# A change to a kernel

A Trainium2 kernel in Tile for eight cores. Each change is traced through the code before it is run; then its result is given, and at the end why.

## The inputs

From the reference program:

~~~python
D_MODEL = 1024
BATCH = 1
SEQ = 1024
DEPTH = 1
CONV_DIM = D_MODEL
CONV_KERNEL = 31
POOL_DIM = D_MODEL
POOL_WINDOWS = (2, 4, 8, 16)
N_POOL_GROUPS = len(POOL_WINDOWS)
POOL_GROUP_DIM = POOL_DIM // N_POOL_GROUPS
POOL_OUT_GROUP_DIM = D_MODEL // N_POOL_GROUPS
D_FF = 2816
FFN_KERNEL = 3
IN_COLS = 2 * CONV_DIM + POOL_DIM + 2 * D_MODEL
EPS = 1e-6
kernel_name = "hybrid_gated_conformer_pool_block"
_drawn_inputs = setup_float32
def setup_float32(seed: int = 0) -> dict:
    key = jax.random.key(0)
    ks = jax.random.split(key, 20)
    f32 = jnp.float32
    nrm = lambda k, shape: jax.random.normal(k, shape, f32)
    L, D = DEPTH, D_MODEL
    return {
        "x": nrm(ks[0], (BATCH, SEQ, D)),
        "w_in": nrm(ks[1], (L, D, IN_COLS)) * D ** -0.5,
        "b_in": nrm(ks[2], (L, IN_COLS)) * 0.02,
        "conv_dw_w": nrm(ks[3], (L, CONV_KERNEL, CONV_DIM)) * CONV_KERNEL ** -0.5,
        "conv_dw_b": nrm(ks[4], (L, CONV_DIM)) * 0.02,
        "conv_ln_g": 1.0 + 0.05 * nrm(ks[5], (L, CONV_DIM)),
        "conv_ln_b": 0.02 * nrm(ks[6], (L, CONV_DIM)),
        "conv_w_out": nrm(ks[7], (L, CONV_DIM, D)) * CONV_DIM ** -0.5,
        "pool_w": nrm(ks[8], (L, N_POOL_GROUPS, POOL_GROUP_DIM, POOL_OUT_GROUP_DIM)) * POOL_GROUP_DIM ** -0.5,
        "pool_scale": 1.0 + 0.05 * nrm(ks[9], (L, D)),
        "mix_w_out": nrm(ks[10], (L, D, D)) * D ** -0.5,
        "norm_mix": 1.0 + 0.05 * nrm(ks[11], (L, D)),
        "ffn_w_up": nrm(ks[12], (L, D, 2 * D_FF)) * D ** -0.5,
        "ffn_dw_w": nrm(ks[13], (L, FFN_KERNEL, 2 * D_FF)) * FFN_KERNEL ** -0.5,
        "ffn_dw_b": nrm(ks[14], (L, 2 * D_FF)) * 0.02,
        "ffn_w_down": nrm(ks[15], (L, D_FF, D)) * D_FF ** -0.5,
        "norm_ffn": 1.0 + 0.05 * nrm(ks[16], (L, D)),
        "norm_final": 1.0 + 0.05 * nrm(ks[17], (D,)),
    }
def setup_float32(seed=0):
    import zlib
    import numpy as np
    out = dict(_drawn_inputs(seed))
    spreads = {}
    factors = {'b_in': 6.445,
     'conv_dw_b': 4.413,
     'conv_ln_g': 2.858,
     'conv_ln_b': 8.0,
     'ffn_dw_b': 4.066,
     'pool_scale': 3.492,
     'norm_ffn': 2.711}
    for name, (base, spread) in spreads.items():
        noise = np.random.default_rng([zlib.crc32(name.encode()), seed]).standard_normal(out[name].shape)
        drawn = base * np.exp(spread * noise) if base else spread * noise
        out[name] = __import__('jax').numpy.asarray(drawn.astype(out[name].dtype))
    for name, factor in factors.items():
        out[name] = (out[name] * factor).astype(out[name].dtype)
    return out
def setup_inputs():
    return {k: jnp.asarray(v).astype(jnp.bfloat16) for k, v in setup_float32(0).items()}
~~~

## The kernel

This version passes the check below. Parts that the changes do not touch are left out, as marked.

~~~python
import concourse.bass as bass
from concourse import mybir
from concourse.libnrt import CoreAddress, get_dma_mask_from_physical, logical_to_physical_core_id
BF = mybir.dt.bfloat16
F32 = mybir.dt.float32
ACT = mybir.ActivationFunctionType
ALU = mybir.AluOpType
ENG = mybir.EngineType
GROUPS = [list(range(8))]
EPS = 1e-6
T = 1024
D = 1024
KW = 31
NS = 36
FM = 256
FX = 384
F0X = 2048
XS = 640
F = 2816
KG = [(0,), (1,), (2, 3), (4, 5), (6, 7)]
XG = [[(0, 4), (1, 5), (2, 6, 3, 7)], [(0, 4, 1, 5), (2, 6, 3, 7)]]
XI = [{k: (g, ks.index(k)) for g, ks in enumerate(gs) for k in ks} for gs in XG]
XK = [0, 4, 1, 5, 2, 6, 3, 7]
KI = {k: (g, ks.index(k)) for g, ks in enumerate(KG) for k in ks}
MESH = ("core_a", "core_b", "hbm")
def input_shard_spec():
    return {
        "conv_dw_w": (None, None, MESH),
        "conv_dw_b": (None, MESH),
    }
def kernel(tc, ins, outs):
    with (
        tc.sbuf_pool(name="sb", bufs=1) as sb,
        tc.sbuf_pool(name="wk", bufs=2) as wk,
        tc.manual_schedule(),
    ):
        steps = _body(tc, tc.nc, ins, outs[0], sb, wk)
        next(steps)
        with tc.psum_pool(name="ps", bufs=8) as psp:
            steps.send((psp, None))
        with tc.psum_pool(name="pacc", bufs=1) as pacc, tc.psum_pool(name="ps2", bufs=5) as psp:
            try:
                steps.send((psp, pacc))
            except StopIteration:
                pass
def _body(tc, nc, ins, out, sb, wk):
    psp, pacc = yield
    def bank(shape, name, dt=F32):
        return psp.tile(shape, dt, tag="ps", name=name)
    epsx = sb.tile([128, 2], F32, name="epsx")
    nc.vector.memset(epsx[:, 0:1], D * EPS)
    nc.vector.memset(epsx[:, 1:2], EPS)
    dum = sb.tile([128, 8], F32, name="dum")
    def preload(func, col, src=None):
        src = epsx[:, 0:1] if src is None else src
        p = src.shape[0]
        nc.scalar.activation(dum[0:p, col:col + 1], src, func, scale=0.0, bias=epsx[0:p, 0:1])
    xo = sb.tile([128, D], BF, name="xo")
    for arm in tc.SwitchCoreId([ENG.SP], n=128):
        rank = arm.logical % 8
        for a, b in ((0, XS), (XS, D)):
            nc.sync.dma_start(out=xo[:, a:b], in_=ins["x"][0, 128 * rank:128 * rank + 128, a:b])
    va0 = sb.tile([8, 128], BF, name="va0")
    nc.scalar.dma_start(out=va0[:], in_=ins["norm_mix"][0].rearrange("(k p) -> k p", p=128))
    cw = sb.tile([KW, 128], BF, name="cw")
    nc.scalar.dma_start(out=cw[:], in_=ins["conv_dw_w"][0])
    preload(ACT.Sqrt, 0)
    wz = sb.tile([128, 512], BF, name="wz")
    nc.vector.memset(wz[:], 0.0)
    def keep_warm(n, name):
        pw = bank([128, 512], name)
        for _ in range(n):
            nc.tensor.matmul(pw[:], lhsT=wz[:, 0:128], rhs=wz[:], start=True, stop=True)
    keep_warm(7, "ps_k0")
    pid_s = nc.sync.partition_id()
    par_s = pid_s % 2
    w_in = ins["w_in"][0].rearrange("(k p) n -> p k n", p=128)
    w_own = [sb.tile([128, 8, 128], BF, name=f"wown{j}") for j in range(3)]
    def load_w(j):
        nc.sync.dma_start(out=w_own[j][:], in_=w_in[:, :, bass.ds(pid_s * 128 + j * 1024, 128)])
    load_w(1)
    load_w(0)
    va1 = sb.tile([6, 128], BF, name="va1")
    b3 = ins["b_in"][0, 0:3072].rearrange("(j r p) -> j r p", r=8, p=128)
    b2 = ins["b_in"][0, 3072:5120].rearrange("(r j p) -> r j p", r=8, p=128)
    nc.sync.dma_start(out=va1[0:3, :], in_=b3[:, bass.ds(pid_s, 1), :].rearrange("j o p -> (j o) p"))
    nc.sync.dma_start(out=va1[3:5, :], in_=b2[bass.ds(pid_s, 1), :, :].rearrange("o j p -> (o j) p"))
    nc.sync.dma_start(out=va1[5:6, :], in_=ins["conv_dw_b"][:])
    ident = sb.tile([128, 128], BF, name="ident")
    nc.gpsimd.memset(ident[:], 0.0)
    nc.gpsimd.affine_select(
# ... lines 92 to 94 left out
    ident32 = sb.tile([128, 128], BF, name="ident32")
    nc.vector.tensor_scalar_mul(ident32[:], ident[:], 32.0)
    hT = [sb.tile([128, 8, len(ks), 128], BF, name=f"hT{g}", tag=f"hT{g}") for g, ks in enumerate(KG)]
    u_ph = sb.tile([128, 4, 256], BF, name="u_ph", tag="u_ph")
    u4 = sb.tile([128, 4, 264], BF, name="u4")
    nc.gpsimd.memset(u4[:, :, 0:8], 0.0)
    snd_p = sb.tile([128, 8, 2, 80], BF, name="snd_p")
    snd_u = sb.tile([128, 8, 128], BF, name="snd_u")
    snd_g = sb.tile([128, 8, 2, 128], BF, name="snd_g", tag="go1")
    rcv_p = sb.tile([128, 8, 2, 80], BF, name="rcv_p")
    rcv_u = sb.tile([128, 8, 128], BF, name="rcv_u")
    rcv_g = sb.tile([128, 8, 2, 128], BF, name="rcv_g", tag="pa1")
    nc.gpsimd.memset(snd_p[:, 0, 0, 0:16], 0.0)
    et = sb.tile([128, 4, NS, 32], BF, name="et", tag="et")
    va_t = sb.tile([128, 8], F32, name="va_t")
    va_b = sb.tile([128, 6], F32, name="va_b")
    def to_columns(dst, src, n):
        pt = bank([128, 64], "ps_t", BF)
        nc.tensor.transpose(pt[:, 0:n], src[0:n, :], ident[0:n, 0:n])
        nc.vector.tensor_copy(dst[:, 0:n], pt[:, 0:n])
    def norm_send(cc, src, ssum, rest, gcol, hs, dst, sems, nm, after=lambda: None):
        sr = sb.tile([128, 2], F32, name=f"sr{nm}")
        nc.scalar.activation(sr[:, 0:1], ssum, ACT.Sqrt, bias=rest)
        after()
        nc.vector.reciprocal(sr[:, 1:2], sr[:, 0:1])
        dt = sb.tile([128, 128], BF, name=f"diag{nm}")
        nc.vector.tensor_scalar_mul(dt[:], ident32[:], sr[:, 1:2])
        pss = []
        for ks in KG:
            ps = bank([128, 2, 128], "ps_x")
            for i, k in enumerate(ks):
                nc.tensor.matmul(
                    ps[:, i, :], lhsT=src[:, 128 * k:128 * k + 128], rhs=dt[:], start=True, stop=True
                )
            pss.append(ps)
        for g, ks in enumerate(KG):
            for i, k in enumerate(ks):
                if g % 2 == 0:
                    nc.vector.tensor_scalar_mul(hs[g][:, i, :], pss[g][:, i, :], gcol(k))
                else:
                    nc.scalar.activation(hs[g][:, i, :], pss[g][:, i, :], ACT.Copy, scale=gcol(k))
            cc.remote_dma_broadcast_einops(
                dst[g][:], hs[g][:], remote_sem=sems[g], repeat="R p k t -> S p R k t"
            )
        for g in range(len(KG)):
            cc.wait_inc(sems[g], 16, acquire=[dst[g][:]])
    def rhs_h(k, h):
        return hT[KI[k][0]][:, 4 * h:4 * h + 4, KI[k][1], :]
    def proj(lhs, h, name):
        ps = bank([128, 512], name)
        for k in range(8):
            nc.tensor.matmul(ps[:], lhsT=lhs(k), rhs=rhs_h(k, h), start=(k == 0), stop=(k == 7))
        return ps
    def uout(h, pg, pv):
        sg = wk.tile([128, 512], BF, name="sg", tag="sg")
        nc.scalar.activation(sg[:], pg[:], ACT.Sigmoid, bias=va_b[:, 1:2])
        nc.vector.scalar_tensor_tensor(
            out=u_ph[:, :, 128 * h:128 * h + 128].rearrange("p q m -> p m q"),
            in0=pv[:].rearrange("p (m q) -> p m q", q=4), scalar=va_b[:, 0:1],
            in1=sg[:].rearrange("p (m q) -> p m q", q=4), op0=ALU.add, op1=ALU.mult,
        )
    cwr = sb.tile([KW, 4, 4, 32], BF, name="cwr")
    rev = sb.tile([KW, 39], BF, name="rev")
# ... lines 158 to 162 left out
    mk = sb.tile([128, 32], BF, name="mk")
# ... lines 164 to 166 left out
    def build_taps():
        ps = bank([128, 4, 39], "ps_w")
        for g in range(4):
            nc.tensor.matmul(
                ps[:, g, :], lhsT=cwr[:, g, :, :].rearrange("k q c -> k (q c)"), rhs=rev[:],
                start=True, stop=True,
            )
        wt = sb.tile([128, 4, NS], F32, name="wt")
        for q in range(4):
            sl = slice(32 * q, 32 * q + 32)
            nc.vector.tensor_copy(wt[sl, :, :], ps[sl, :, 3 - q:39 - q])
        for g in range(4):
            nc.gpsimd.tensor_tensor(
                et[:, g, :, :], mk[:].unsqueeze(1).to_broadcast([128, NS, 32]),
                wt[:, g, :].unsqueeze(2).to_broadcast([128, NS, 32]), ALU.mult,
            )
    def shuffle_in(h):
        ps = bank([128, 4, 128], "ps_si")
        for g in range(4):
            for q in range(4):
                nc.tensor.matmul(
                    ps[32 * q:32 * q + 32, g, :], lhsT=ident[:, 32 * g:32 * g + 32],
                    rhs=u_ph[:, q, 128 * h:128 * h + 128], start=True, stop=True, skip_group_check=True,
                )
        nc.vector.tensor_copy(u4[:, 0:2, 8 + 128 * h:136 + 128 * h], ps[:, 0:2, :])
        nc.scalar.copy(u4[:, 2:4, 8 + 128 * h:136 + 128 * h], ps[:, 2:4, :])
    def conv(h):
        ps = bank([128, 4, 128], "ps_c")
        for g in range(4):
            for j in range(9):
                nc.tensor.matmul(
                    ps[:, g, :], lhsT=et[:, g, 4 * j:4 * j + 4, :].rearrange("p s c -> p (s c)"),
                    rhs=u4[:, g, 8 + 128 * h - j:136 + 128 * h - j], start=(j == 0), stop=(j == 8),
                )
        y4 = wk.tile([128, 4, 128], BF, name="y4", tag="y4")
        nc.vector.tensor_copy(y4[:, 0:2, :], ps[:, 0:2, :])
        nc.scalar.copy(y4[:, 2:4, :], ps[:, 2:4, :])
        return y4
    def shuffle_out(h, y4):
        ps = bank([128, 4, 128], "ps_so")
# ... lines 207 to 214 left out
        if h == 0:
            nc.vector.tensor_scalar_add(dst, src, va_b[:, 5:6])
        else:
            nc.scalar.activation(dst, src, ACT.Identity, bias=va_b[:, 5:6])
    sums = []
    sumt = sb.tile([128, 3200], F32, name="sumt", tag="sumt")
    rcv_pf = rcv_p[:].rearrange("p r x t -> p (r x) t")
    def pool_sum(g):
        prev = sums[g - 1] if g else rcv_pf
        sh = 1 << g
        n = 16 - 4 * g
        lo = 2 * sh - 1
        o = (0, 1280, 2240, 2880)[g]
        cur = sumt[:, o:o + n * 80].rearrange("p (n t) -> p n t", n=n)
        off = 0 if g == 0 else 4
        nc.gpsimd.tensor_tensor(
            cur[:, :, lo:80], prev[:, off:off + n, lo:80], prev[:, off:off + n, lo - sh:80 - sh], ALU.add
        )
        sums.append(cur)
    def pool_fix():
        for g in range(4):
            nc.gpsimd.tensor_tensor(
                sums[g][:, 0:3:2, 16:32], sums[g][:, 0:3:2, 16:32],
                cor[:, g, :].unsqueeze(1).to_broadcast([128, 2, 16]), ALU.mult
            )
    def pool_out(g):
        nc.vector.scalar_tensor_tensor(
            out=pooled[:, 2 * g:2 * g + 2, :].rearrange("p r (x t) -> p (r x) t", x=2),
            in0=sums[g][:, 0:4, 16:80], scalar=1.0 / (2 << g),
            in1=rcv_pf[:, 4 * g:4 * g + 4, 16:80], op0=ALU.mult, op1=ALU.subtract,
        )
    with tc.collective(
        replica_groups=GROUPS, shared_outs=[t[:] for t in hT] + [rcv_p[:], rcv_u[:], rcv_g[:]], sems=8
    ) as cc:
        to_columns(va_t, va0, 8)
        ss = sb.tile([128, 4], F32, name="ss")
        junk = wk.tile([128, D], BF, name="junk", tag="junk")
        nc.scalar.activation(junk[:, 0:XS], xo[:, 0:XS], ACT.Square, accum_out=ss[:, 0:1])
        nc.vector.scalar_tensor_tensor(
            out=junk[:, XS:D], in0=xo[:, XS:D], scalar=1.0, in1=xo[:, XS:D], op0=ALU.mult, op1=ALU.mult,
            accum_out=ss[:, 1:2],
        )
        nc.vector.tensor_scalar_add(ss[:, 2:3], ss[:, 1:2], D * EPS)
        hs0 = [sb.tile([128, len(ks), 128], BF, name=f"hsa{g}", tag=f"hs{g}") for g, ks in enumerate(KG)]
        norm_send(cc, xo, ss[:, 0:1], ss[:, 2:3], lambda k: va_t[:, k:k + 1], hs0, hT, cc.sems[0:5], "a")
        preload(ACT.Sigmoid, 1, hs0[3][:, 1, 0:1])
        identf = sb.tile([128, 128], F32, name="identf")
        nc.vector.tensor_copy(identf[:], ident[:])
        pairf = sb.tile([128, 128], F32, name="pairf")
        for i in range(2):
            nc.vector.tensor_tensor(pairf[:, 64 * i:64 * i + 64], identf[:, 0:64], identf[:, 64:128], ALU.add)
        onesm = sb.tile([128, 128], BF, name="onesm")
        nc.vector.memset(onesm[:], 1.0 / 1024.0)
        onesf = sb.tile([128, 128], F32, name="onesf")
        nc.vector.memset(onesf[:], 1.0)
        nhalf = sb.tile([128, 2], F32, name="nhalf")
        nc.vector.memset(nhalf[:], -0.5)
        corr = sb.tile([128, 8, 4, 16], F32, name="corr")
        io = sb.tile([128, 16], F32, name="io")
# ... lines 274 to 280 left out
        cor = sb.tile([128, 4, 16], F32, name="cor")
        nc.vector.tensor_copy(cor[:], corr[:, bass.ds(pid_v, 1), :, :].rearrange("p o g t -> p (o g) t"))
        hm4 = sb.tile([128, 4], F32, name="hm4")
        nc.vector.memset(hm4[:], 1.0)
        nc.vector.memset(hm4[:, 0:1], 0.0)
        hm = sb.tile([128, 2], F32, name="hm")
        nc.vector.tensor_copy(hm[:, 0:1], hm4[:, bass.ds(pid_v // 2, 1)])
        nc.vector.tensor_scalar(hm[:, 1:2], hm[:, 0:1], -1.0, 1.0, op0=ALU.mult, op1=ALU.add)
        nc.vector.tensor_copy(
            cwr[:], cw[:].rearrange("k (g c) -> k g c", g=4).unsqueeze(2).to_broadcast([KW, 4, 4, 32])
        )
        keep_warm(3, "ps_k1")
        pgv = [[bank([128, 512], "ps_gv") for h in range(2)] for j in range(2)]
        for k in range(8):
            for j in (1, 0):
                for h in range(2):
                    nc.tensor.matmul(
                        pgv[j][h][:], lhsT=w_own[j][:, k, :], rhs=rhs_h(k, h), start=(k == 0), stop=(k == 7)
                    )
            if k == 2:
                to_columns(va_b, va1, 6)
                build_taps()
        vb = sb.tile([24, 128], BF, name="vb")
        w_gab = sb.tile([128, 8, 256], BF, name="w_gab", tag="go0")
        w_p = sb.tile([128, 4, 2, 256], BF, name="w_p", tag="pa0")
        ps_b = sb.tile([128, D], BF, name="ps_b")
        w_u = sb.tile([128, 8, 2, FM], BF, name="w_u")
        vf = sb.tile([4, 2, FM + FX], BF, name="vf")
        gfr = sb.tile([128, 512], BF, name="gfr")
        xe = sb.tile([128, 2, 512], BF, name="xe")
        nc.vector.tensor_copy(w_own[2][0:1, 0, 0:1], hT[4][0:1, 7, 1, 0:1])
        load_w(2)
        nc.sync.dma_start(out=w_gab[:], in_=w_in[:, :, bass.ds(pid_s * 256 + 3072, 256)])
        for i, n in enumerate(("conv_ln_g", "conv_ln_b", "norm_ffn")):
            nc.sync.dma_start(out=vb[8 * i:8 * i + 8, :], in_=ins[n][0].rearrange("(k p) -> k p", p=128))
        def load_full(t, name, parts, which):
            v = ins[name][0].rearrange("(k p) n -> p k n", p=128)
            n = 8 // parts
            for h in which:
                nc.sync.dma_start(out=t[:, n * h:n * h + n, :], in_=v[:, n * h:n * h + n, :])
        nc.sync.dma_start(out=w_p[:], in_=ins["pool_w"][0].rearrange("g (k p) n -> p g k n", p=128))
        nc.sync.dma_start(out=ps_b[:], in_=ins["pool_scale"][0:1, :].to_broadcast([128, D]))
        w_o = sb.tile([128, 8, D], BF, name="w_o", tag="w_o")
        load_full(w_o, "conv_w_out", 4, range(4))
        w_m = sb.tile([128, 8, D], BF, name="w_m", tag="w_m")
        for j in range(2):
            for c0, cols in ((0, bass.ds(pid_s * FM + F * j, FM)), (FM, bass.ds(par_s * FX + F0X + F * j, FX))):
                n = FX if c0 else FM
                nc.sync.dma_start(out=vf[0:3, j, c0:c0 + n], in_=ins["ffn_dw_w"][0, :, cols])
                nc.sync.dma_start(out=vf[3:4, j, c0:c0 + n], in_=ins["ffn_dw_b"][:, cols])
        for e in range(2):
            nc.sync.dma_start(
                out=gfr[64 * e:64 * e + 64, :],
                in_=ins["norm_final"][512 * e:512 * e + 512].unsqueeze(0).to_broadcast([64, 512]),
            )
            for xh in range(2):
# ... lines 337 to 340 left out
        def load_ffn():
            up_v = ins["ffn_w_up"][0].rearrange("(k p) n -> p k n", p=128)
            for k in range(0, 8, 4):
                for j in range(2):
                    nc.sync.dma_start(
                        out=w_u[:, k:k + 4, j, :], in_=up_v[:, k:k + 4, bass.ds(pid_s * FM + F * j, FM)]
                    )
            w_x = sb.tile([128, 8, 2, FX], BF, name="w_x", tag="sumt")
            for j in range(2):
                nc.sync.dma_start(out=w_x[:, :, j, :], in_=up_v[:, :, bass.ds(par_s * FX + F0X + F * j, FX)])
            return w_x
# ... lines 352 to 355 left out
        vb_t = sb.tile([128, 24], F32, name="vb_t")
        to_columns(vb_t, vb, 24)
        vb_c = sb.tile([128, 24], BF, name="vb_c")
        nc.vector.tensor_copy(vb_c[:], vb_t[:])
        lnw = sb.tile([128, 2, 8, 128], BF, name="lnw")
# ... lines 361 to 376 left out
        )
        cc.wait_inc(cc.sems[5], 16, acquire=[rcv_p[:]])
        y0 = conv(0)
        y1 = conv(1)
        def gab(j, h):
            ps = proj(lambda k: w_gab[:, k, 128 * j:128 * j + 128], h, "ps_g")
            nc.scalar.activation(
                snd_g[:, :, j, 64 * h:64 * h + 64], ps[:].rearrange("p (s t) -> p s t", s=8),
                ACT.Sigmoid, bias=va_b[:, 3 + j:4 + j],
            )
# ... lines 387 to 390 left out
        )
        cc.wait_inc(cc.sems[6], 16, acquire=[rcv_u[:]])
        pool_sum(0)
        pool_sum(1)
# ... lines 395 to 399 left out
        sq = sb.tile([128, 8, 128], BF, name="sq", tag="sq")
# ... lines 401 to 411 left out
        cen = sb.tile([128, 8, 128], BF, name="cen")
# ... lines 413 to 419 left out
        st = sb.tile([128, 6], F32, name="st")
# ... lines 421 to 428 left out
        dln = sb.tile([128, 128], F32, name="dln")
# ... lines 430 to 433 left out
        z = sb.tile([128, 8, 128], BF, name="z")
        sz = sb.tile([128, 8, 128], BF, name="sz", tag="sz")
        def silu_in(h):
            c = slice(4 * h, 4 * h + 4)
            nc.vector.tensor_tensor(
                z[:, c, :], cen[:, c, :], pln[:].unsqueeze(1).to_broadcast([128, 4, 128]), ALU.mult
            )
            nc.vector.tensor_tensor(z[:, c, :], z[:, c, :], lnw[:, 1, c, :], ALU.add)
            nc.scalar.activation(sz[:, c, :], z[:, c, :], ACT.Sigmoid)
# ... lines 443 to 447 left out
        )
        cc.wait_inc(cc.sems[7], 16, acquire=[rcv_g[:]])
    for h in range(2):
        c = slice(4 * h, 4 * h + 4)
        nc.vector.tensor_tensor(z[:, c, :], z[:, c, :], sz[:, c, :], ALU.mult)
    pooled = sb.tile([128, 8, 128], BF, name="pooled")
# ... lines 454 to 456 left out
    w_x = load_ffn()
    psp, pacc = yield
    pm = [pacc.tile([128, 512], F32, name=f"ps_m{xh}") for xh in range(2)]
    for xh in range(2):
        nc.tensor.matmul(pm[xh][:], lhsT=ident[:], rhs=xe[:, xh, :], start=True, stop=False, skip_group_check=True)
    def halves(xh, lhs, rhs, last=False):
        for e in range(2):
            nc.tensor.matmul(
                pm[xh][64 * e:64 * e + 64, :], lhsT=lhs, rhs=rhs(512 * e, 512 * e + 512),
                start=False, stop=last, skip_group_check=True,
            )
    gv = rcv_g[:].rearrange("p r j t -> p (r j) t")
    mg = sb.tile([128, 8, 128], BF, name="mg")
    pa = [bank([128, 4, 128], "ps_a") for _ in range(2)]
    def conv_out(q, kh):
        for oo in range(4):
            o = 4 * q + oo
            for k in range(4 * kh, 4 * kh + 4):
                nc.tensor.matmul(
                    pa[q][:, oo, :], lhsT=w_o[:, k, 128 * o:128 * o + 128], rhs=z[:, k, :],
                    start=(k == 0 and oo == 0), stop=(k == 7), skip_group_check=True,
                )
    def gate_a(q):
        t1 = wk.tile([128, 4, 128], BF, name="t1", tag="t1")
        nc.vector.tensor_tensor(t1[:], pa[q][:], gv[:, 4 * q:4 * q + 4, :], ALU.mult)
        return t1
    def pool_mm(q):
# ... lines 484 to 492 left out
        t2 = wk.tile([128, 4, 128], BF, name="t2", tag="t2")
# ... lines 494 to 504 left out
    preload(ACT.Sqrt, 2, sz[:, 7, 0:1])
    def mix(xh, ks):
        for k in ks:
            halves(xh, mg[:, k, 64 * xh:64 * xh + 64], lambda a, b: w_m[:, k, a:b])
    x1b = sb.tile([128, 2, 512], BF, name="x1b")
    s2 = sb.tile([128, 8], F32, name="s2")
    hg = [[sb.tile([128, 8, len(ks), 64], BF, name=f"hg{xh}{g}") for g, ks in enumerate(gs)] for xh, gs in enumerate(XG)]
    hs1 = [[sb.tile([128, len(ks), 64], BF, name=f"hsb{xh}{g}") for g, ks in enumerate(gs)] for xh, gs in enumerate(XG)]
    gcol = vb_t[:, 16:24].rearrange("p (e c) -> p c e", e=2)
    def row_sums(xh, s, col):
        junk = wk.tile([128, 512], BF, name="junk2", tag="junk")
        nc.scalar.activation(junk[:], pm[xh][:], ACT.Square, accum_out=s[:, col:col + 1])
    def row_root(xh, s, col, pn):
        nc.tensor.matmul(pn[:, xh:xh + 1], lhsT=pairf[:], rhs=s[:, col:col + 1], start=True, stop=True)
        nc.scalar.activation(s[:, col + 2:col + 3], pn[:, xh:xh + 1], ACT.Sqrt, bias=epsx[:, 0:1])
        nc.vector.reciprocal(s[:, col + 4:col + 5], s[:, col + 2:col + 3])
    def turn(xh):
        dt = sb.tile([128, 128], BF, name=f"diag{xh}")
        nc.vector.tensor_scalar_mul(dt[:], ident32[:], s2[:, xh + 4:xh + 5])
        res, c = [], 0
        for ks in XG[xh]:
            n = len(ks) // 2
            ps = bank([128, n, 128], "ps_x")
            for i in range(n):
                nc.tensor.matmul(
                    ps[:, i, :], lhsT=x1b[:, xh, 128 * (c + i):128 * (c + i) + 128], rhs=dt[:], start=True, stop=True
                )
            res.append((ps, c, n))
            c += n
        return res
    def send_h(cc, xh, res, s0):
        for g, (ps, c, n) in enumerate(res):
            nc.vector.tensor_tensor(
                hs1[xh][g][:].rearrange("p (c e) t -> p c e t", e=2),
                ps[:].rearrange("p c (e t) -> p c e t", e=2),
                gcol[:, c:c + n, :].unsqueeze(3).to_broadcast([128, n, 2, 64]), ALU.mult,
            )
            cc.remote_dma_broadcast_einops(
                hg[xh][g][:], hs1[xh][g][:], remote_sem=cc.sems[s0 + g], repeat="R p k t -> S p R k t"
            )
    pt = bank([128, 10, 4], "ps_t", BF)
    vf_t = sb.tile([128, 10, 4], F32, name="vf_t")
    for f in range(5):
        for j in range(2):
            nc.tensor.transpose(pt[:, 2 * f + j, :], vf[:, j, 128 * f:128 * f + 128], ident[0:4, 0:4])
    mix(0, range(8))
    row_sums(0, s2, 0)
    nc.vector.tensor_copy(x1b[:, 0, :], pm[0][:])
    pn = bank([128, 2], "ps_n")
    mix(1, range(3))
    with tc.collective(replica_groups=GROUPS, shared_outs=[t[:] for ts in hg for t in ts], sems=5) as cc:
        row_root(0, s2, 0, pn)
        mix(1, range(3, 8))
        ra = turn(0)
        keep_warm(2, "ps_k2")
        send_h(cc, 0, ra, 0)
        row_sums(1, s2, 1)
        nc.vector.tensor_copy(x1b[:, 1, :], pm[1][:])
        row_root(1, s2, 1, pn)
        keep_warm(3, "ps_k3")
        rb = turn(1)
        send_h(cc, 1, rb, 3)
        for g in range(5):
            cc.wait_inc(cc.sems[g], 16, acquire=[(hg[0] + hg[1])[g][:]])
    nc.vector.tensor_copy(vf_t[:], pt[:])
    preload(ACT.Gelu_apprx_tanh, 3, s2[:, 3:4])
    wd_v = ins["ffn_w_down"][0, 0:F0X, :].rearrange("(r f p) n -> f p r n", f=2, p=128)
    w_d0 = [sb.tile([128, len(ks), D], BF, name=f"wd0{g}", tag=f"hT{g}") for g, ks in enumerate(KG)]
    w_d1 = sb.tile([128, 8, D], BF, name="wd1", tag="w_m")
    w_dx = sb.tile([128, 6, D], BF, name="wdx")
    nc.vector.tensor_copy(w_d0[0][0:1, 0, 0:1], hg[1][1][0:1, 7, 3, 0:1])
    for g, ks in enumerate(KG):
        nc.sync.dma_start(out=w_d0[g][:], in_=wd_v[0, :, ks[0]:ks[-1] + 1, :])
    for r in range(0, 8, 4):
        nc.sync.dma_start(out=w_d1[:, r:r + 4, :], in_=wd_v[1, :, r:r + 4, :])
    def load_wdx():
        nc.vector.tensor_copy(w_dx[0:1, 0, 0:1], act[1][0:1, 0, 7, 0:1])
        for i, off in enumerate((par_s * FX + F0X, par_s * (-FX) + (F0X + FX))):
            nc.sync.dma_start(
                out=w_dx[:, 3 * i:3 * i + 3, :],
                in_=ins["ffn_w_down"][0, bass.ds(off, FX), :].rearrange("(x p) n -> p x n", p=128),
            )
    def wd(f, r, a, b):
        if f == 0:
            return w_d0[KI[r][0]][:, KI[r][1], a:b]
        return w_d1[:, r, a:b] if f == 1 else w_dx[:, r, a:b]
    hq = sb.tile([128, 8, 2, 130], BF, name="hq", tag="et")
    def gather_pair():
        prev, own = bass.ds((pid_v // 2 * 2 + 7) % 8, 1), bass.ds(pid_v // 2 * 2, 2)
        o = 0
        for xh in range(2):
            for g, ks in enumerate(XG[xh]):
                k = slice(o % 8, o % 8 + len(ks))
                o += len(ks)
                t = hg[xh][g]
                nc.vector.tensor_copy(
                    hq[:, k, xh, 2:130].rearrange("p k (r t) -> p r k t", r=2), t[:, own, :, :]
                )
                last = t[:, prev, :, 62:64].rearrange("p o k t -> p (o k) t")
                if xh == 0:
                    nc.vector.tensor_scalar_mul(hq[:, k, 0, 0:2], last, hm[:, 0:1])
                    nc.vector.tensor_scalar_mul(hq[:, k, 1, 0:2], t[:, 7, :, 62:64], hm[:, 1:2])
                else:
                    nc.vector.scalar_tensor_tensor(
                        out=hq[:, k, 1, 0:2], in0=last, scalar=hm[:, 0:1], in1=hq[:, k, 1, 0:2],
                        op0=ALU.mult, op1=ALU.add,
                    )
    act = [sb.tile([128, 2, 8, 64], BF, name=f"act{f}", tag=("sq", "sz")[f]) for f in range(2)]
    acts = [sb.tile([128, 2, 8, 64], BF, name=f"acts{f}", tag=("go0", "go1")[f]) for f in range(2)]
    actx = sb.tile([128, 2, 3, 2, 64], BF, name="actx", tag="u_ph")
    actl = sb.tile([128, 3, 2, 64], BF, name="actl", tag="pa1")
    actp = sb.tile([128, 3, 2, 64], BF, name="actp")
    ubt = sb.tile([128, 4 * (2 + T) + 6 * 260], BF, name="ubt", tag="w_o")
    def ub(j, f, h):
        if h is None:
            c = 4 * (2 + T) + (3 * j + f) * 260
            return ubt[:, c:c + 260]
        c = (2 * j + f) * (2 + T)
        return ubt[:, c:c + 2 + T]
    for j in range(2):
        for f in range(2):
            nc.gpsimd.memset(ub(j, f, 0)[:, 0:2], 0.0)
    def up_mm(ps, j, f, h, i):
        k = XK[i]
        if h is None:
            nc.tensor.matmul(
                ps[:, 0:260], lhsT=w_x[:, k, j, 128 * f:128 * f + 128], rhs=hq[:, i, :, :].rearrange("p s t -> p (s t)"),
                start=(i == 0), stop=(i == 7),
            )
        else:
            g, c = XI[h][k]
            nc.tensor.matmul(
                ps[:], lhsT=w_u[:, k, j, 128 * f:128 * f + 128], rhs=hg[h][g][:, :, c, :],
                start=(i == 0), stop=(i == 7),
            )
    def conv3(ps, j, f, h):
        row = 2 * (f + (2 if h is None else 0)) + j
        col = lambda q: vf_t[:, row, q:q + 1]
        b = ub(j, f, h)
        yt = wk.tile([128, 512], F32, name="y", tag="y", bufs=3)
        yb = wk.tile([128, 512], BF, name="yb", tag="yb", bufs=4)
        if h is None:
            y, yo = (t[:, 0:256].rearrange("p (s t) -> p s t", s=2) for t in (yt, yb))
            b = b.rearrange("p (s t) -> p s t", s=2)
            nc.scalar.copy(ub(j, f, h), ps[:, 0:260])
            src = ps[:, 0:260].rearrange("p (s t) -> p s t", s=2)[:, :, 2:130]
            taps = [b[:, :, q:q + 128] for q in range(2)]
        else:
            t0 = 512 * h
            y, yo, src = yt[:], yb[:], ps[:]
            nc.scalar.copy(b[:, t0 + 2:t0 + 514], ps[:])
            taps = [b[:, t0 + q:t0 + q + 512] for q in range(2)]
        nc.scalar.activation(y, src, ACT.Identity, scale=col(2), bias=col(3))
        nc.vector.scalar_tensor_tensor(out=y, in0=taps[1], scalar=col(1), in1=y, op0=ALU.mult, op1=ALU.add)
        nc.vector.scalar_tensor_tensor(out=yo, in0=taps[0], scalar=col(0), in1=y, op0=ALU.mult, op1=ALU.add)
        done[j, f, h] = yb
    half = lambda h: [(j, f, h) for f in range(2) for j in range(2)]
    first = half(0)
    order = first + [(j, f, None) for f in range(3) for j in range(2)] + half(1)
    done = {}
    pss = {g: bank([128, 512], "ps_u") for g in first}
    for i in range(4):
        for g in first:
            up_mm(pss[g], *g, i)
    for g in first:
        for i in range(4, 8):
            up_mm(pss[g], *g, i)
    gather_pair()
    def gelu_gate(f, h):
        n = 256 if h is None else 512
        ge = wk.tile([128, 512], BF, name="ge", tag="ge")
        nc.scalar.activation(ge[:, 0:n], done[0, f, h][:, 0:n], ACT.Gelu_apprx_tanh)
        if h is None:
            nc.vector.tensor_tensor(
                actx[:, :, f, :, :].rearrange("p d s t -> p s d t"),
# ... lines 680 to 682 left out
            return
        eng = nc.gpsimd if h == 0 else nc.vector
        eng.tensor_tensor(act[f][:, h, :, :].rearrange("p s t -> p (s t)"), ge[:], done[1, f, h][:], ALU.mult)
        cc.remote_dma_broadcast_einops(
            acts[f][:, h, :, :], act[f][:, h, :, :], remote_sem=cc.sems[2 * h + f], rearrange="R p S f -> S p R f"
        )
    def own_act(cc):
        nc.vector.tensor_copy(
            actl[:], actx[:, bass.ds(pid_v % 2, 1), :, :, :].rearrange("p o f s t -> p (o f) s t")
        )
        for f in range(2):
            cc.wait_inc(cc.sems[f], 16, acquire=[acts[f][:, 0, :, :]])
        for arm in tc.SwitchCoreId([ENG.Pool], n=128):
            rank, node = arm.logical % 8, arm.node_id_4
            peer = logical_to_physical_core_id(arm.logical - rank + (rank ^ 1), node)
            to = CoreAddress.from_physical(peer)
            cc.remote_dma(
                actp[:], actx[:, (rank ^ 1) % 2, :, :, :], remote_sem=cc.sems[4], pid=to.pnc, routing_id=to.rid,
                dma_engine_mask=get_dma_mask_from_physical(arm.pa.phys, peer),
            )
            cc.wait_inc(
                cc.sems[4], get_dma_mask_from_physical(peer, arm.pa.phys).bit_count(), acquire=[actp[:]]
            )
    s3 = sb.tile([128, 6], F32, name="s3")
    g32 = sb.tile([128, 512], BF, name="g32", tag="z")
    nc.gpsimd.tensor_scalar_mul(g32[:], gfr[:], 32.0)
    with tc.collective(
        replica_groups=GROUPS, shared_outs=[t[:] for t in acts] + [actp[:]], sems=5
    ) as cc:
        late = None
        for g in order:
            if g not in pss:
                pss[g] = bank([128, 512], "ps_u")
                for i in range(8):
                    up_mm(pss[g], *g, i)
            conv3(pss[g], *g)
            if late:
                gelu_gate(*late)
                if late == (1, 0):
                    load_wdx()
                if late == (2, None):
                    own_act(cc)
                late = None
            if g[0] == 1:
                late = g[1:]
        gelu_gate(*late)
        for f in range(2):
            cc.wait_inc(cc.sems[2 + f], 16, acquire=[acts[f][:, 1, :, :]])
    blocks = [(f, r) for f in range(3) for r in range(8 if f < 2 else 6)]
    def down(xh, which):
        for f, r in which:
            if f < 2:
                lhs = acts[f][:, xh, r, :]
            else:
                lhs = (actl if r < 3 else actp)[:, r % 3, xh, :]
            halves(xh, lhs, lambda a, b: wd(f, r, a, b), f == 2 and r == 5)
    senders = [[(1, 4, 1, 0), (4, 8, 1, 1)], [(1, 2, 1, 2), (2, 4, 1, 3), (4, 8, 2, 4)]]
    pieces = [[(0, 0), (1, 0)], [(0, 0), (2, 0), (1, 0), (2, 1)]]
    fin = sb.tile([128, 2, 8, 512], BF, name="fin", tag="w_o")
    x2g = sb.tile([128, 2, 512], F32, name="x2g", tag="pa0")
    yo = sb.tile([128, 2, 512], BF, name="yo", tag="x1b")
    with tc.collective(replica_groups=GROUPS, shared_outs=[fin[:]], sems=6) as cc:
        preload(ACT.Sqrt, 4, act[1][:, 1, 7, 0:1])
        cc.wait_entry_barrier(synchronizes=[fin[:]])
        def norm_out(xh):
            rs = s3[:, xh + 4:xh + 5]
            nc.scalar.activation(yo[:, xh, 0:256], x2g[:, xh, 0:256], ACT.Copy, scale=rs)
            nc.vector.tensor_scalar_mul(yo[:, xh, 256:512], x2g[:, xh, 256:512], rs)
            for arm in tc.SwitchCoreId([ENG.Pool, ENG.SP] + [ENG.Activation] * xh, n=128):
                rank, node = arm.logical % 8, arm.node_id_4
                first = logical_to_physical_core_id(arm.logical - rank, node)
                to = CoreAddress.from_physical(first)
                if rank:
                    _, _, n, s0 = next(s for s in senders[xh] if s[0] <= rank < s[1])
                    w = 512 // n
                    for c in range(n):
                        cc.remote_dma(
                            fin[:, xh, rank, w * c:w * c + w], yo[:, xh, w * c:w * c + w],
                            remote_sem=cc.sems[s0 + c], pid=to.pnc, routing_id=to.rid,
                            dma_engine_mask=get_dma_mask_from_physical(arm.pa.phys, first),
                        )
                    continue
                rows = out[0, 512 * xh:512 * xh + 512, :].rearrange("(R t) n -> t R n", t=64)
                queue = [nc.sync, nc.scalar if xh else nc.sync]
                for e in range(2):
                    queue[e].dma_start(
                        out=rows[:, 0, 512 * e:512 * e + 512], in_=yo[64 * e:64 * e + 64, xh, :]
                    )
                for i, c in pieces[xh]:
                    r0, r1, n, s0 = senders[xh][i]
                    arrivals = sum(
                        get_dma_mask_from_physical(
                            logical_to_physical_core_id(arm.logical + r, node), first
                        ).bit_count() for r in range(r0, r1)
                    )
                    w = 512 // n
                    cc.wait_inc(cc.sems[s0 + c], arrivals, acquire=[fin[:, xh, r0:r1, w * c:w * c + w]])
                    for e in range(2):
                        a = 512 * e + w * c
                        queue[e].dma_start(
                            out=rows[:, r0:r1, a:a + w], in_=fin[64 * e:64 * e + 64, xh, r0:r1, w * c:w * c + w]
                        )
        down(0, blocks)
        row_sums(0, s3, 0)
        nc.vector.tensor_tensor(x2g[:, 0, :], pm[0][:], g32[:], ALU.mult)
        down(1, blocks[:4])
        pn = bank([128, 2], "ps_n")
        row_root(0, s3, 0, pn)
        norm_out(0)
# ... lines 792 to 797 left out
~~~

## The check

Each version is built for the chip and then run in the instruction-level simulator with its race detector on. The run must end, and the outputs must be finite and agree with the reference within bounds. A version can fail by a data race, a semaphore race, a deadlock, NaN or inf, wrong values, a read of memory that it has not written, or a refusal by the build. The simulator fills memory that was never written with NaN and refuses most reads of bytes that still belong to an earlier tile. Tile gives a tile its slot at its first write; tiles of one tag take their slots in the order in which the code first writes them, while other ready work may be reordered; a deadlock over slots is found when the kernel is built. The race detector takes semaphore waits and drains, with what follows from them, as order. Queue order serves between TensorE's matmuls and transposes, except in the row-tile case below; on another engine it does not order a compute instruction's write after an earlier compute instruction's read, whatever the distance. It also counts as data races, when nothing orders them, two engines on one PSUM bank and 32-partition quadrant, reads included; two matmuls from different row tiles of one tiling mode into one bank and quadrant; and two Pool instructions in which different Q7 cores both read or both write the same 16 partitions, the cores being counted from each operand's start partition. A wait on an engine's compute instruction covers its earlier compute instructions. Most reads of SBUF or PSUM bytes last written under another tensor's name are refused, padding included.

## Change 1, to the kernel above

~~~diff
--- before.py
+++ after.py
@@ -56,10 +56,20 @@
         p = src.shape[0]
         nc.scalar.activation(dum[0:p, col:col + 1], src, func, scale=0.0, bias=epsx[0:p, 0:1])
     xo = sb.tile([128, D], BF, name="xo")
+    w_in = ins["w_in"][0].rearrange("(k p) n -> p k n", p=128)
+    w_own = [sb.tile([128, 8, 128], BF, name=f"wown{j}") for j in range(3)]
+    va1 = sb.tile([6, 128], BF, name="va1")
+    b3 = ins["b_in"][0, 0:3072].rearrange("(j r p) -> j r p", r=8, p=128)
+    b2 = ins["b_in"][0, 3072:5120].rearrange("(r j p) -> r j p", r=8, p=128)
     for arm in tc.SwitchCoreId([ENG.SP], n=128):
         rank = arm.logical % 8
-        for a, b in ((0, XS), (XS, D)):
-            nc.sync.dma_start(out=xo[:, a:b], in_=ins["x"][0, 128 * rank:128 * rank + 128, a:b])
+        nc.sync.dma_start(out=xo[:], in_=ins["x"][0, 128 * rank:128 * rank + 128, :])
+        for j in (1, 0):
+            c = 128 * rank + 1024 * j
+            nc.sync.dma_start(out=w_own[j][:], in_=w_in[:, :, c:c + 128])
+        nc.sync.dma_start(out=va1[0:3, :], in_=b3[:, rank, :])
+        nc.sync.dma_start(out=va1[3:5, :], in_=b2[rank, :, :])
+        nc.sync.dma_start(out=va1[5:6, :], in_=ins["conv_dw_b"][:])
     va0 = sb.tile([8, 128], BF, name="va0")
     nc.scalar.dma_start(out=va0[:], in_=ins["norm_mix"][0].rearrange("(k p) -> k p", p=128))
     cw = sb.tile([KW, 128], BF, name="cw")
@@ -74,18 +84,8 @@
     keep_warm(7, "ps_k0")
     pid_s = nc.sync.partition_id()
     par_s = pid_s % 2
-    w_in = ins["w_in"][0].rearrange("(k p) n -> p k n", p=128)
-    w_own = [sb.tile([128, 8, 128], BF, name=f"wown{j}") for j in range(3)]
     def load_w(j):
         nc.sync.dma_start(out=w_own[j][:], in_=w_in[:, :, bass.ds(pid_s * 128 + j * 1024, 128)])
-    load_w(1)
-    load_w(0)
-    va1 = sb.tile([6, 128], BF, name="va1")
-    b3 = ins["b_in"][0, 0:3072].rearrange("(j r p) -> j r p", r=8, p=128)
-    b2 = ins["b_in"][0, 3072:5120].rearrange("(r j p) -> r j p", r=8, p=128)
-    nc.sync.dma_start(out=va1[0:3, :], in_=b3[:, bass.ds(pid_s, 1), :].rearrange("j o p -> (j o) p"))
-    nc.sync.dma_start(out=va1[3:5, :], in_=b2[bass.ds(pid_s, 1), :, :].rearrange("o j p -> (o j) p"))
-    nc.sync.dma_start(out=va1[5:6, :], in_=ins["conv_dw_b"][:])
     ident = sb.tile([128, 128], BF, name="ident")
     nc.gpsimd.memset(ident[:], 0.0)
     nc.gpsimd.affine_select(
@@ -115,10 +115,10 @@
     def norm_send(cc, src, ssum, rest, gcol, hs, dst, sems, nm, after=lambda: None):
         sr = sb.tile([128, 2], F32, name=f"sr{nm}")
         nc.scalar.activation(sr[:, 0:1], ssum, ACT.Sqrt, bias=rest)
-        after()
         nc.vector.reciprocal(sr[:, 1:2], sr[:, 0:1])
         dt = sb.tile([128, 128], BF, name=f"diag{nm}")
         nc.vector.tensor_scalar_mul(dt[:], ident32[:], sr[:, 1:2])
+        after()
         pss = []
         for ks in KG:
             ps = bank([128, 2, 128], "ps_x")
@@ -246,7 +246,6 @@
     with tc.collective(
         replica_groups=GROUPS, shared_outs=[t[:] for t in hT] + [rcv_p[:], rcv_u[:], rcv_g[:]], sems=8
     ) as cc:
-        to_columns(va_t, va0, 8)
         ss = sb.tile([128, 4], F32, name="ss")
         junk = wk.tile([128, D], BF, name="junk", tag="junk")
         nc.scalar.activation(junk[:, 0:XS], xo[:, 0:XS], ACT.Square, accum_out=ss[:, 0:1])
@@ -256,7 +255,8 @@
         )
         nc.vector.tensor_scalar_add(ss[:, 2:3], ss[:, 1:2], D * EPS)
         hs0 = [sb.tile([128, len(ks), 128], BF, name=f"hsa{g}", tag=f"hs{g}") for g, ks in enumerate(KG)]
-        norm_send(cc, xo, ss[:, 0:1], ss[:, 2:3], lambda k: va_t[:, k:k + 1], hs0, hT, cc.sems[0:5], "a")
+        norm_send(cc, xo, ss[:, 0:1], ss[:, 2:3], lambda k: va_t[:, k:k + 1], hs0, hT, cc.sems[0:5], "a",
+                  after=lambda: to_columns(va_t, va0, 8))
         preload(ACT.Sigmoid, 1, hs0[3][:, 1, 0:1])
         identf = sb.tile([128, 128], F32, name="identf")
         nc.vector.tensor_copy(identf[:], ident[:])
@@ -297,7 +297,7 @@
                     nc.tensor.matmul(
                         pgv[j][h][:], lhsT=w_own[j][:, k, :], rhs=rhs_h(k, h), start=(k == 0), stop=(k == 7)
                     )
-            if k == 2:
+            if k == 1:
                 to_columns(va_b, va1, 6)
                 build_taps()
         vb = sb.tile([24, 128], BF, name="vb")
@@ -552,16 +552,35 @@
     nc.vector.tensor_copy(x1b[:, 0, :], pm[0][:])
     pn = bank([128, 2], "ps_n")
     mix(1, range(3))
+    hq = sb.tile([128, 8, 2, 130], BF, name="hq", tag="et")
+    def up_mm(ps, j, f, h, i):
+        k = XK[i]
+        if h is None:
+            nc.tensor.matmul(
+                ps[:, 0:260], lhsT=w_x[:, k, j, 128 * f:128 * f + 128], rhs=hq[:, i, :, :].rearrange("p s t -> p (s t)"),
+                start=(i == 0), stop=(i == 7),
+            )
+        else:
+            g, c = XI[h][k]
+            nc.tensor.matmul(
+                ps[:], lhsT=w_u[:, k, j, 128 * f:128 * f + 128], rhs=hg[h][g][:, :, c, :],
+                start=(i == 0), stop=(i == 7),
+            )
+    half = lambda h: [(j, f, h) for f in range(2) for j in range(2)]
+    first = half(0)
     with tc.collective(replica_groups=GROUPS, shared_outs=[t[:] for ts in hg for t in ts], sems=5) as cc:
         row_root(0, s2, 0, pn)
-        mix(1, range(3, 8))
+        mix(1, range(3, 6))
         ra = turn(0)
+        mix(1, range(6, 8))
         keep_warm(2, "ps_k2")
         send_h(cc, 0, ra, 0)
         row_sums(1, s2, 1)
         nc.vector.tensor_copy(x1b[:, 1, :], pm[1][:])
         row_root(1, s2, 1, pn)
-        keep_warm(3, "ps_k3")
+        pss = {g: bank([128, 512], "ps_u") for g in first}
+        for g in first:
+            up_mm(pss[g], *g, 0)
         rb = turn(1)
         send_h(cc, 1, rb, 3)
         for g in range(5):
@@ -588,7 +607,6 @@
         if f == 0:
             return w_d0[KI[r][0]][:, KI[r][1], a:b]
         return w_d1[:, r, a:b] if f == 1 else w_dx[:, r, a:b]
-    hq = sb.tile([128, 8, 2, 130], BF, name="hq", tag="et")
     def gather_pair():
         prev, own = bass.ds((pid_v // 2 * 2 + 7) % 8, 1), bass.ds(pid_v // 2 * 2, 2)
         o = 0
@@ -624,19 +642,6 @@
     for j in range(2):
         for f in range(2):
             nc.gpsimd.memset(ub(j, f, 0)[:, 0:2], 0.0)
-    def up_mm(ps, j, f, h, i):
-        k = XK[i]
-        if h is None:
-            nc.tensor.matmul(
-                ps[:, 0:260], lhsT=w_x[:, k, j, 128 * f:128 * f + 128], rhs=hq[:, i, :, :].rearrange("p s t -> p (s t)"),
-                start=(i == 0), stop=(i == 7),
-            )
-        else:
-            g, c = XI[h][k]
-            nc.tensor.matmul(
-                ps[:], lhsT=w_u[:, k, j, 128 * f:128 * f + 128], rhs=hg[h][g][:, :, c, :],
-                start=(i == 0), stop=(i == 7),
-            )
     def conv3(ps, j, f, h):
         row = 2 * (f + (2 if h is None else 0)) + j
         col = lambda q: vf_t[:, row, q:q + 1]
@@ -658,12 +663,9 @@
         nc.vector.scalar_tensor_tensor(out=y, in0=taps[1], scalar=col(1), in1=y, op0=ALU.mult, op1=ALU.add)
         nc.vector.scalar_tensor_tensor(out=yo, in0=taps[0], scalar=col(0), in1=y, op0=ALU.mult, op1=ALU.add)
         done[j, f, h] = yb
-    half = lambda h: [(j, f, h) for f in range(2) for j in range(2)]
-    first = half(0)
     order = first + [(j, f, None) for f in range(3) for j in range(2)] + half(1)
     done = {}
-    pss = {g: bank([128, 512], "ps_u") for g in first}
-    for i in range(4):
+    for i in range(1, 4):
         for g in first:
             up_mm(pss[g], *g, i)
     for g in first:
@@ -736,9 +738,8 @@
             else:
                 lhs = (actl if r < 3 else actp)[:, r % 3, xh, :]
             halves(xh, lhs, lambda a, b: wd(f, r, a, b), f == 2 and r == 5)
-    senders = [[(1, 4, 1, 0), (4, 8, 1, 1)], [(1, 2, 1, 2), (2, 4, 1, 3), (4, 8, 2, 4)]]
-    pieces = [[(0, 0), (1, 0)], [(0, 0), (2, 0), (1, 0), (2, 1)]]
-    fin = sb.tile([128, 2, 8, 512], BF, name="fin", tag="w_o")
+    senders = [[(1, 4, 0, 0), (4, 8, 0, 1)], [(1, 2, 0, 2), (2, 4, 0, 3), (4, 8, 1, 4)]]
+    fin = sb.tile([128, 2, 4, D], BF, name="fin", tag="w_o")
     x2g = sb.tile([128, 2, 512], F32, name="x2g", tag="pa0")
     yo = sb.tile([128, 2, 512], BF, name="yo", tag="x1b")
     with tc.collective(replica_groups=GROUPS, shared_outs=[fin[:]], sems=6) as cc:
@@ -748,40 +749,41 @@
             rs = s3[:, xh + 4:xh + 5]
             nc.scalar.activation(yo[:, xh, 0:256], x2g[:, xh, 0:256], ACT.Copy, scale=rs)
             nc.vector.tensor_scalar_mul(yo[:, xh, 256:512], x2g[:, xh, 256:512], rs)
-            for arm in tc.SwitchCoreId([ENG.Pool, ENG.SP] + [ENG.Activation] * xh, n=128):
+            for arm in tc.SwitchCoreId([ENG.Pool, ENG.SP], n=128):
                 rank, node = arm.logical % 8, arm.node_id_4
                 first = logical_to_physical_core_id(arm.logical - rank, node)
                 to = CoreAddress.from_physical(first)
                 if rank:
-                    _, _, n, s0 = next(s for s in senders[xh] if s[0] <= rank < s[1])
-                    w = 512 // n
-                    for c in range(n):
+                    _, _, by_e, s0 = next(s for s in senders[xh] if s[0] <= rank < s[1])
+                    p = 64 * (rank % 2)
+                    for e in range(2):
                         cc.remote_dma(
-                            fin[:, xh, rank, w * c:w * c + w], yo[:, xh, w * c:w * c + w],
-                            remote_sem=cc.sems[s0 + c], pid=to.pnc, routing_id=to.rid,
+                            fin[p:p + 64, xh, rank // 2, 512 * e:512 * e + 512], yo[64 * e:64 * e + 64, xh, :],
+                            remote_sem=cc.sems[s0 + by_e * e], pid=to.pnc, routing_id=to.rid,
                             dma_engine_mask=get_dma_mask_from_physical(arm.pa.phys, first),
                         )
                     continue
-                rows = out[0, 512 * xh:512 * xh + 512, :].rearrange("(R t) n -> t R n", t=64)
-                queue = [nc.sync, nc.scalar if xh else nc.sync]
+                rows = out[0, 512 * xh:512 * xh + 512, :].rearrange("(i p) n -> p i n", p=128)
                 for e in range(2):
-                    queue[e].dma_start(
-                        out=rows[:, 0, 512 * e:512 * e + 512], in_=yo[64 * e:64 * e + 64, xh, :]
+                    nc.sync.dma_start(
+                        out=rows[0:64, 0, 512 * e:512 * e + 512], in_=yo[64 * e:64 * e + 64, xh, :]
                     )
-                for i, c in pieces[xh]:
-                    r0, r1, n, s0 = senders[xh][i]
+                for r0, r1, by_e, s0 in senders[xh]:
                     arrivals = sum(
                         get_dma_mask_from_physical(
                             logical_to_physical_core_id(arm.logical + r, node), first
                         ).bit_count() for r in range(r0, r1)
                     )
-                    w = 512 // n
-                    cc.wait_inc(cc.sems[s0 + c], arrivals, acquire=[fin[:, xh, r0:r1, w * c:w * c + w]])
-                    for e in range(2):
-                        a = 512 * e + w * c
-                        queue[e].dma_start(
-                            out=rows[:, r0:r1, a:a + w], in_=fin[64 * e:64 * e + 64, xh, r0:r1, w * c:w * c + w]
-                        )
+                    for c in range(1 + by_e):
+                        cols = slice(512 * c, 512 * c + 512) if by_e else slice(0, D)
+                        cc.wait_inc(cc.sems[s0 + c], arrivals * (2 - by_e), acquire=[fin[:, xh, r0 // 2:r1 // 2, cols]])
+                        if r0 == 1:
+                            nc.sync.dma_start(out=rows[64:128, 0, cols], in_=fin[64:128, xh, 0, cols])
+                        if r1 > 2:
+                            i0 = (r0 + 1) // 2
+                            nc.sync.dma_start(
+                                out=rows[:, i0:r1 // 2, cols], in_=fin[:, xh, i0:r1 // 2, cols]
+                            )
         down(0, blocks)
         row_sums(0, s3, 0)
         nc.vector.tensor_tensor(x2g[:, 0, :], pm[0][:], g32[:], ALU.mult)
~~~

### Trace

**1. The hunks in order.**
- Head: `xo` becomes one DMA. `w_own[1]`, `w_own[0]` and `va1` are loaded inside the SP switch, with `rank` as a Python number.
- Old load block: removed, while `load_w` stays for j=2.
- `norm_send`: `after()` moves below the `diag` write, and `to_columns(va_t, va0, 8)` becomes that callback.
- Projection loop: `to_columns(va_b...)` and `build_taps()` move from k==2 to k==1.
- Second half: `hq`, `up_mm`, `half` and `first` move up. `mix(1)` is split around `turn(0)`. `keep_warm(3, "ps_k3")` is replaced by four `ps_u` banks and `up_mm(..., 0)`, ahead of `turn(1)`.
- Later: the first up loop becomes `range(1, 4)`.
- Tail: `fin` becomes [128, 2, 4, D], with new senders, semaphore counts and output DMAs. ACT leaves the switch.

**2. Head loads.** For rank 0, c is 1024 and then 0; for rank 7, c is 1920 and then 896. This matches `pid_s * 128 + j * 1024`. `b3` is [3, 8, 128], so `b3[:, rank, :]` is [3, 128]. `b2` is [8, 2, 128], so `b2[rank]` is [2, 128]. Rows 0:3, 3:5 and 5:6 fill all six rows of `va1`. `xo[:]` covers columns 0 to 1023, which is what the Square (0:640) and the DVE op (640:1024) read. The three tiles are now created above the switch, before their use. Nothing is left unwritten.

**3. norm_send and k==1.** Could `gcol(k)` read `va_t` before its write? `after()` runs before the `pss` loop, and the first `tensor_scalar_mul(hs[g]..., gcol(k))` follows that loop, so the write is earlier in the program. Bank order is also unchanged: k0, ps_t, five ps_x, k1, four gv, ps_t, ps_w. With 8 slots, the gv banks take those of k0, ps_t, x0 and x1, and the next two take x2 and x3, all released by then. At k==1 the callback needs `va1`, `cwr` and `rev`, all built earlier. This one holds.

**4. Split mix and early hq.** `mix(1, range(3, 6))` and `mix(1, range(6, 8))` together give 3 to 7. `turn(0)` writes `ps_x` banks, not `pm[1]`, so the accumulation is not cut. `row_sums(1...)` still follows k=7. Moving the `hq` tile() call claims nothing, because the slot comes at the first write in `gather_pair()`, after `conv` has finished reading `et`.

**5. PSUM slots of the second pool.** The pool is `tc.psum_pool(name="ps2", bufs=5)`, and every `bank()` uses the tag "ps". `pm[0]` and `pm[1]` are in `pacc`. The first writes in this region come in this order:
- `pt`, written by the ten transposes of `vf`. Its only reader is `nc.vector.tensor_copy(vf_t[:], pt[:])`, which stands after the collective.
- `pn`, last read by the Sqrt of `row_root(1, ...)`.
- `turn(0)`: XG[0] has three groups, so three banks. The total is now 5 of 5.
- `ps_k2`: it waits for one `turn(0)` bank, which `send_h(cc, 0, ...)` on DVE frees. That does not need `ps_k2`, so it proceeds.

At `row_root(1, ...)` the held slots are `pt` and `pn`. The other three become free: two once `send_h` has read the remaining `turn(0)` banks, and the third because `ps_k2` has no reader. After the Sqrt, `pn` is free as well, so four slots are available and one belongs to `pt`.

**6. The four new banks.** `pss = {g: bank([128, 512], "ps_u") for g in first}` has four keys: (0,0,0), (1,0,0), (0,1,0) and (1,1,0). Each is written by `up_mm(pss[g], *g, 0)` and so takes a slot. Occupancy is now `pt` plus four `ps_u`, which is 5 of 5. The `ps_u` banks are held until `conv3(pss[g], *g)`, in the next collective, after i=1..7.

**7. turn(1) after that.** XG[1] has two groups, so `turn(1)` calls `bank([128, n, 128], "ps_x")` twice, with n=2. Which of the five slots can be released for the first? A `ps_u` slot needs `conv3`, written after the waits for `hg`, and `conv3` reads `vf_t`. The `pt` slot needs the `vf_t` copy, which is on DVE behind `send_h(cc, 1, rb, 3)`. That `tensor_tensor` reads the very `ps_x` bank that has no slot. The loop is: `turn(1)` matmul → slot of `pt` → `vf_t` copy → earlier DVE `send_h(1)` → `turn(1)` matmul.

Does the removed `ps_k3` restore a slot? It was one bank with no reader, free again after its matmuls. In the old order `turn(1)` faced only `pt` and passing tenants, so two banks could be found. Four long-lived banks have replaced one short-lived bank.

Could reordering break the loop? If the `vf_t` copy were hoisted above `send_h(1)`, `pt` would be freed, the first `ps_x` would get it, and the second could follow after the first DVE read. The kernel body runs under `tc.manual_schedule()`, which points to the written order on each engine, and then nothing hoists the copy. The cycle stands in that order.

**8. What the early up_mm reads.** For h=0, i=0, XK[0] is 0 and XI[0][0] is (0, 0), so `rhs=hg[0][0][:, :, 0, :]`. The bytes from the other cores are confirmed only by `cc.wait_inc(cc.sems[g], 16, acquire=[(hg[0] + hg[1])[g][:]])`, for g=0, which still stands after `send_h(cc, 1, rb, 3)`. The new matmuls come before it. The Trainium skill's DMA page says that only the full semaphore increment means that the data has landed. No printed wait on `sems[0]` precedes this read, so it is a second fault: an early read of `hg[0][0]`. It needs a built kernel to show itself. `w_u` was loaded by `load_ffn()` before the yield, so that operand is written.

**9. The remaining up loop.** i=0 early, then `range(1, 4)`, then `range(4, 8)`: each index occurs once, with start at i=0 and stop at i=7. The accumulation is complete.

**10. Tail.** `fin` is 2·4·1024·2 = 16384 bytes per partition, equal to the old 2·8·512·2. Rank 1 writes partitions 64:128 of index 0; rank 4 writes 0:64 of index 2; rank 7 writes 64:128 of index 3.

For `by_e=0` both e copies increment one semaphore, and the wait is `arrivals * 2`. For (4, 8, 1, 4) semaphores 4 and 5 each get one copy per sender, and the wait is `arrivals * 1`. The semaphores used are 0 to 5 of `sems=6`.

Output rows: (1, 4) gives `rows[64:128, 0]` and i0=1 to 2. (1, 2) gives only the former. (2, 4) gives 1:2, and (4, 8) gives 2:4. Together with rank 0's own 0:64, every row is written once. All queues used are SP, so dropping ACT from the switch fits.

**11. Weighing.** The head, the norm, the taps and the tail all hold. Two faults are in one place. The slot cycle of step 7 is met first, since a deadlock over slots is found at build. The unacquired read of step 8 would follow as an unwritten read or a data race if the scheduler freed `pt` early. The forecast is that the build stops on a deadlock, with `turn(1)` waiting for a PSUM slot.

Verdict before the run: it deadlocks (chance of passing: 4 in 100).

### Result

The version deadlocked.

~~~text
concourse.bass_interp.DeadlockException: Deadlock detected!
Tile ps_x_1634 (needed by I-1635, InstMatmult from kernel.py::529) is waiting for a slot of tag 'ps' of pool 'ps2' (bufs=5); all of that tag's slots are held by ps_t_1546, ps_u_1624, ps_u_1625, ps_u_1626, ps_u_1627.
If the tiles on a line above must be live at the same time, raise bufs= for their tag or give some of them another tag.
Core 0, ins I-1636, InstMatmult from kernel.py::529 deadlocked waiting for instruction I-1635, InstMatmult from kernel.py::529 to start in instruction I-1636
Core 0, ins I-1638, InstMatmult from kernel.py::529 deadlocked waiting for instruction I-1635, InstMatmult from kernel.py::529 to start in instruction I-1638
Core 0, ins I-1640, InstTensorTensor from kernel.py::537 deadlocked waiting for instruction I-1636, InstMatmult from kernel.py::529 to complete in instruction I-1640
Core 0, ins I-1640, InstTensorTensor from kernel.py::537 deadlocked waiting for instruction I-1635, InstMatmult from kernel.py::529 to complete in instruction I-1640
Core 0, ins I-1641, InstRemoteDMABroadcastHostgenTriggerAnt from kernel.py::542 deadlocked waiting for instruction I-1640, InstTensorTensor from kernel.py::537 to complete in instruction I-1641
Core 0, ins I-1642, InstTensorTensor from kernel.py::537 deadlocked 
~~~

## Trying a fix

Step 7 found this: `ps_x_1634` is `turn(1)`'s bank; `ps_t_1546` is `pt`, beside `ps_u_1624` to `ps_u_1627`. The `vf_t` copy must precede `send_h(cc, 1, rb, 3)` on DVE, keeping the early matmuls. Step 8's early read of `hg[0][0]` needs its `wait_inc` first.

~~~diff
--- before.py
+++ after.py
@@ -579,4 +579,6 @@
         nc.vector.tensor_copy(x1b[:, 1, :], pm[1][:])
         row_root(1, s2, 1, pn)
+        nc.vector.tensor_copy(vf_t[:], pt[:])
+        cc.wait_inc(cc.sems[0], 16, acquire=[hg[0][0][:]])
         pss = {g: bank([128, 512], "ps_u") for g in first}
         for g in first:
@@ -584,7 +586,6 @@
         rb = turn(1)
         send_h(cc, 1, rb, 3)
-        for g in range(5):
+        for g in range(1, 5):
             cc.wait_inc(cc.sems[g], 16, acquire=[(hg[0] + hg[1])[g][:]])
-    nc.vector.tensor_copy(vf_t[:], pt[:])
     preload(ACT.Gelu_apprx_tanh, 3, s2[:, 3:4])
     wd_v = ins["ffn_w_down"][0, 0:F0X, :].rearrange("(r f p) n -> f p r n", f=2, p=128)
~~~

With `pt` released, four `ps_u` banks leave one slot. The first `turn(1)` bank takes it, and the first DVE read in `send_h` releases it for the second, so no loop remains. The early matmuls now wait for 16 on `sems[0]`, which needs only the first sends of all cores. The remaining risk is a fault hidden by the build stop, above all in the new tail's counts and partition ranges; step 10 supports those, so a pass is likely. Chance of passing: 83 in 100.

The patched version passed the check.

The patched version passed: with the `vf_t` copy moved and the first `wait_inc` brought forward, no deadlock or race is reported; it was not run on a chip. The patch cures both faults and keeps the early matmuls, though `turn(1)` now queues on TensorE behind the wait for `sems[0]`. The two moves were not tested apart. "must precede" is too strong: by the code, `bufs=6` likely ends the slot deadlock too, as PSUM has an eighth bank.

## Why change 1 failed

The rule, from the message: a tile cannot start when all slots of its tag are held by tiles that cannot end before it starts. Before the change one `ps_k3` bank without a reader stood ahead of `turn(1)`, so `pt` could keep its slot until after the collective.

The early read has its own rule: `wait_inc` makes this core's later accesses to the acquired buffers wait, not those that stand before it. In the kernel before the change, every read of `hg` came after those waits.

On a chip. The build stops while the instructions are being ordered, so no program exists and nothing reaches a chip.

The trace in hindsight. The forecast was right. Steps 5 to 7 decided it and hold.

The failed build settles the doubt of step 7 about hoisting the copy: it was not hoisted. The slot identities in step 3 were partly a guess, and its word on `rev` rested on left-out lines. Its list of what the callback needs also misses `ident` and `mk`, and parts of how both are built are left out as well.

The second fault of step 8, the early read of `hg[0][0]`, was never run by itself, since the build stopped first. By the code it is real: `wait_inc` holds no engine by itself, and the early `up_mm` stood before it. The patched version's pass also bears out the verdicts of steps 9 and 10 on the up loop and the tail, which the failed build could not test.

To carry over. When accumulators are opened earlier, count the slots of their PSUM tag at the next allocation, including a tile whose only reader comes later on an engine that must first read the new tile. Also check that the `wait_inc` that acquires a remotely written buffer stands before the moved read.
